# A change to a kernel

A Trainium2 kernel in raw Bass. Each change is traced through the code before it is run; then its result is given, and at the end why.

## The inputs

From the reference program:

~~~python
D_MODEL = 1024
BATCH = 1
SEQ = 1024
DEPTH = 2
CTX_LEN = 256
GRID_W = 64
N_MIXERS = 2
NA_HEADS = 16
NA_HEAD_DIM = D_MODEL // NA_HEADS
NA_WIN_ROWS = 8
NA_WIN_COLS = 16
DIFF_HEADS = 8
DIFF_HEAD_DIM = D_MODEL // (2 * DIFF_HEADS)
ROPE_THETA = 10000.0
Q_BLOCK = 128
N_EXPERTS = 16
N_GROUPS = 4
EXPERTS_PER_GROUP = N_EXPERTS // N_GROUPS
TOP_K = 2
D_EXPERT = 1024
N_MOD = 6
NORM_EPS = 1e-6
N_NA_LAYERS = (DEPTH + 1) // 2
N_DIFF_LAYERS = DEPTH // 2
kernel_name = "hybrid_natten_diffattn_grouped_moe_dit"
_drawn_inputs = setup_inputs
def setup_inputs(seed: int = 0) -> dict:
    key = jax.random.key(seed)
    ks = jax.random.split(key, 19)
    d = D_MODEL
    inv = d ** -0.5
    def normal(k, shape, std):
        return jax.random.normal(k, shape, jnp.float32) * std
    return {
        "x": normal(ks[0], (BATCH, SEQ, d), 1.0),
        "c": normal(ks[1], (BATCH, d), 1.0),
        "ctx": normal(ks[2], (BATCH, CTX_LEN, d), 1.0),
        "c_ctx": normal(ks[3], (d,), 1.0),
        "mod_w": normal(ks[4], (DEPTH, d, N_MOD * d), 0.5 * inv),
        "mod_b": normal(ks[5], (DEPTH, N_MOD * d), 0.02),
        "norm_mix": 1.0 + normal(ks[6], (DEPTH, d), 0.02),
        "norm_ffn": 1.0 + normal(ks[7], (DEPTH, d), 0.02),
        "w_qkv": normal(ks[8], (DEPTH, d, 3 * d), inv),
        "w_o": normal(ks[9], (DEPTH, d, d), inv),
        "na_rpb": normal(ks[10], (N_NA_LAYERS, NA_HEADS, 2 * NA_WIN_ROWS - 1, 2 * NA_WIN_COLS - 1), 0.1),
        "diff_lambda": normal(ks[11], (N_DIFF_LAYERS, 4, DIFF_HEAD_DIM), 0.1),
        "diff_subln": 1.0 + normal(ks[12], (N_DIFF_LAYERS, 2 * DIFF_HEAD_DIM), 0.02),
        "router_w": normal(ks[13], (d, N_EXPERTS), inv),
        "router_b": normal(ks[14], (N_EXPERTS,), 0.01),
        "expert_w_gate": normal(ks[15], (DEPTH, N_EXPERTS, d, D_EXPERT), inv),
        "expert_w_up": normal(ks[16], (DEPTH, N_EXPERTS, d, D_EXPERT), inv),
        "expert_w_down": normal(ks[17], (DEPTH, N_EXPERTS, D_EXPERT, d), D_EXPERT ** -0.5),
        "final_norm": 1.0 + normal(ks[18], (d,), 0.02),
    }
def setup_inputs(seed=0):
    import zlib
    import numpy as np
    out = dict(_drawn_inputs(seed))
    spreads = {}
    factors = {'norm_mix': 3.398, 'na_rpb': 4.908, 'diff_subln': 8.0, 'final_norm': 2.908}
    for name, (base, spread) in spreads.items():
        noise = np.random.default_rng([zlib.crc32(name.encode()), seed]).standard_normal(out[name].shape)
        drawn = base * np.exp(spread * noise) if base else spread * noise
        out[name] = jnp.asarray(drawn.astype(out[name].dtype))
    for name, factor in factors.items():
        out[name] = (out[name] * factor).astype(out[name].dtype)
    return out
~~~

## The kernel

This version passes the check below. Parts that the changes do not touch are left out, as marked.

~~~python
# ... lines 1 to 5 stand in the diff
F32 = mybir.dt.float32
I32 = mybir.dt.int32
ACT = mybir.ActivationFunctionType
ALU = mybir.AluOpType
AX = mybir.AxisListType
P = 128
D = 1024
KD = D // P
SEQ, CTX = 1024, 256
LT, CT = SEQ // P, CTX // P
NT = LT + CT
NTOK = SEQ + CTX
GRID_W = 64
HALF = 512
NMOD = 6
NE, NG, EPG = 16, 4, 4
# ... lines 22 to 29 left out
NEAR = 3 * P
DROWS = 2 * GRID_H - 1
TILES = (NT, LT)
ROOMS = ((144, 320, 296, 232, 200, 160, 152, 144, 144, 144, 136, 128, 128, 128, 128),
# ... lines 34 to 42 stand in the diff
RESTS = tuple(2 * TILES[l] * P // REST[l] + NE for l in range(2))
SLOTS = tuple(SLOT0[l][FIXED] + (RESTS[l] + 1) * P for l in range(2))
NBLOCKS = tuple(n // P for n in SLOTS)
ROOM_MAX = max(max(r) for r in ROOMS)
ROOM0 = max(r[0] for r in ITEMS)
LAM_INIT = 0.8 - 0.6 * math.exp(-0.3 * (2 - 1))
C_ID, C_TRI, C_ONE, C_PERM = 0, 128, 256, 384
# ... lines 50 to 61 left out
def shape_constants():
# ... lines 63 to 86 left out
    c[:, C_RANK:] = np.concatenate([(*o, FIXED) for o in RANKS])
# ... lines 88 to 91 left out
                          (t % GRID_W).astype(np.float32)[:, None] * freq], axis=-1)
    cos, sin = np.cos(ang).T, np.sin(ang).T
# ... lines 94 to 99 stand in the diff
    def then(self, ins):
        ins.then_inc(self.sem, 1)
        self.n += 1
        self.eng.wait_ge(self.sem, self.base + self.n)
# ... lines 104 to 111 left out
def build(nc, a):
    out = a["out"]
    dram = lambda name, shape, dt=F32: nc.dram_tensor(name, shape, dt, kind="Internal").ap()
    mods = dram("mods", [2, 2, NMOD * D])
    toep = dram("toep", [3, BLOCK_W, 16 * DROWS, BLOCK_W])
    h_dram = dram("h_rows", [NTOK, D])
    x_rows = dram("x_rows", [SEQ, D])
    slot_pairs = dram("slot_pairs", [SEQ, 2], I32)
# ... lines 120 to 134 left out
    with top:
# ... lines 136 to 141 left out
        table = sb(top, "table", [P, 64], I32)
# ... lines 143 to 145 left out
        ident = con[:, C_ID:C_ID + P]
# ... lines 147 to 152 left out
        UNIT = 4 * HALF
# ... lines 154 to 229 left out
        EARLY = (("q", 0, 512), ("k", 0, 512), ("q", 512, 512), ("k", 512, 512))
# ... lines 231 to 240 left out
        def mix_norm(l, source, hT, wq, w_in):
            T = NT
            with ExitStack() as c:
                junk = sb(c, "junk", [P, D])
                diag = sb(c, "rstd_diagonal", [P, 2, P])
                s_ss, s_rstd, s_sc, s_x, s_tr, s_eva, s_evd = (sem(c, n) for n in (
# ... lines 247 to 250 left out
                else:
                    YR = 5
# ... lines 253 to 259 left out
                at = lambda u, lag: 0 <= u - lag < T
# ... lines 261 to 347 left out
                def _(pool):
                    def gather(t):
                        if t >= YR:
                            pool.wait_ge(s_x, t - YR + 1)
                        for i in range(2):
                            nc.gpsimd.indirect_dma_start(out=y[:, t % YR, i, :], out_offset=None, in_=ys,
                                                         in_offset=bass.IndirectOffsetOnAxis(slots[:, t, i:i + 1], 0)).then_inc(s_in[t % YR], 16)
# ... lines 355 to 365 left out
        def ffn_norm(l, rw, oT, wo, wo_in, wq):
            T = TILES[l]
            PAIRS = T // 2
            HK = KD // 2
            streams = 2 if T > LT else 1
            with ExitStack() as c:
# ... lines 372 to 387 left out
                s_rows, s_y, s_g, s_x, s_ss, s_rstd, s_sc, s_h, s_tr, s_eva, s_evd, s_rt, s_lp, s_rw, s_ps = (sem(c, n) for n in (
# ... lines 389 to 675 left out
        def neighbourhood(hT, oT, wo_in, wq, w_in):
            with ExitStack() as c:
# ... lines 678 to 688 left out
                T_INT, T_EDGE, T_ALL = 0, NEAR + CTX, 2 * (NEAR + CTX)
# ... lines 690 to 694 left out
                NPIECE, RING = 4 * len(UNITS), 3
# ... lines 696 to 719 left out
                NS = len(order)
                N_INT, N_LAT = 6, LT
# ... lines 722 to 1209 left out
        def differential(hT, oT, wo_in, wq, w_in):
            with ExitStack() as c:
# ... lines 1212 to 1250 left out
                NM, NQK, NROT, NC = len(chunks), 5, 4, 6
# ... lines 1252 to 1318 left out
                def _(pe):
# ... lines 1320 to 1393 left out
                    def group(g, par, first=False, last=False):
                        for t in range(LT):
                            final = last and t == LT - 1
# ... lines 1397 to 1535 left out
                def _(dve):
# ... lines 1537 to 1571 left out
                    def maxima(g, t, which=(0, 1, 2)):
                        at = (g * LT + t) * NC
# ... lines 1574 to 1652 left out
        def load_piece(sp, l, ring, p_in, e, q):
            part = lambda n: a[n].rearrange("l e d f -> (l e d) f")[bass.ds((e + l * NE) * D, D), :].rearrange("(k p) f -> p k f", p=P)
            if q < 4:
                sp.dma_start(ring[:, q, :, 0:256], part("expert_w_gate")[:, :, q * 256:(q + 1) * 256]).then_inc(p_in[q], 16)
                sp.dma_start(ring[:, q, :, 256:512], part("expert_w_up")[:, :, q * 256:(q + 1) * 256]).then_inc(p_in[q], 16)
            else:
                sp.dma_start(ring[:, q], part("expert_w_down")[:, :, (q - 4) * HALF:(q - 3) * HALF]).then_inc(p_in[q], 16)
        def experts(l, ring, p_in, token, gate, xg, s_xg):
# ... lines 1661 to 1687 stand in the diff
                own = sb(c, "item_gate", [P, 2, 1])
                xT = sb(c, "item_xT", [P, KD, CM])
# ... lines 1690 to 1693 left out
                s_ix, s_own, s_part, s_xt, s_xT, s_gu, s_sg, s_a, s_y, s_yT, s_yt, s_yr, s_st, s_go = (sem(c, n) for n in (
# ... lines 1695 to 1700 left out
                if l == 1:
                    at_z = rows[:, 2, HALF:HALF + 4]
                    at_zi = slots[:, LT:NT, :].rearrange("p t i -> p (t i)")
                    flat = lambda q, r: ring[:, q, :, :].rearrange("p k f -> p (k f)")[:, r * D:(r + 1) * D]
                    pair = ((x[:, LT, :], x[:, LT + 1, :]), (yr[:, 1, :], yr[:, 2, :]), (xg[:, 1, :], xg[:, 2, :]),
                            (flat(0, 0), flat(0, 1)), (flat(0, 2), flat(0, 3)), (flat(1, 0), flat(1, 1)), (flat(1, 2), flat(1, 3)),
                            (flat(2, 0), flat(2, 1)))
                    freed = (0, 0, 0, 2, 2, 4, 4, 6)
                    zrow, zjunk = flat(2, 2), flat(2, 3)
                    zpair = (flat(3, 0), flat(3, 1))
# ... lines 1711 to 1719 stand in the diff
                W = T * NE
                NB_ALL = NBLOCKS[l]
                B0, C0 = len(blocks(0)), room(0)
                work = ring[:, 4:6, :, :].rearrange("p q k f -> p (q k f)")
# ... lines 1724 to 1734 left out
                key, rank, room_of, slot0, jump, order = (r(n, NE) for n in ("key", "rank", "room", "slot0", "jump", "order"))
# ... lines 1736 to 1748 left out
                s_sig, s_ch, s_cnt, s_pos, s_tok, s_inv, s_idx, s_inv0, s_idx0, s_twice = (sem(c, n) for n in (
# ... lines 1750 to 1754 left out
                CH_OH, CH_BLK, CH_GATE, CH_FIRST, CH_END, CH_TABLE = [0], [0, 0], [0], [0, 0], [0], [0]
# ... lines 1756 to 1758 left out
                xtb = lambda r, head=False: bank(r % 4 if head else (0, 1, 6, 7)[r % 4])
                rowb = (6, 7, 3)
                count = lambda eng: eng.value_load(nitem[0:1, 0:1], min_val=F + 1, max_val=F + RESTS[l])
                @block.vector
                def _(dve):
# ... lines 1764 to 1827 left out
                    total = bank(7, 256, 256 + NE)
# ... lines 1829 to 1891 left out
                    def item_tables():
                        ch.then(v.tensor_scalar(nitem[:, :], src[:, NE - 1:NE], float(F), None, ALU.add))
                        i3 = cmpt[:, :].rearrange("p (i e) -> p i e", e=NE)
                        ch.then(v.tensor_tensor(i3, bc(con[:, C_IOTA:C_HALF].unsqueeze(2), [P, 64, NE]), bc(src[:, :].unsqueeze(1), [P, 64, NE]), ALU.is_ge))
                        ch.then(v.tensor_reduce(tab[:, :], i3, AX.X, ALU.add))
                        ch.then(v.tensor_copy(table[:, 0:F], order[:, 0:F]))
# ... lines 1898 to 1904 stand in the diff
                        dve.wait_ge(s_xg, 16 * B0)
                        v.tensor_copy(token[:, B0:], TOK[:, B0:]).then_inc(s_idx, 1)
# ... lines 1907 to 1914 left out
                    def take_x(j):
                        m = per_round(j)
                        for r in range(KD // m):
                            dve.wait_ge(s_xt, turned(j) + r + 5)
# ... lines 1919 to 1925 stand in the diff
                        for b, (r0, r1) in enumerate(blocks(j)):
                            r = r1 - r0
                            nc.vector.tensor_scalar(yr[0:r, b, :], rows[0:r, 0, :], gates(j, b, 0, r), None, ALU.mult).then_inc(s_part, 1)
                            dve.wait_ge(s_part, halves(j) + 2 * b + 1)
                            nc.vector.scalar_tensor_tensor(out=yr[0:r, b, :], in0=rows[0:r, 1, :], scalar=gates(j, b, 1, r), in1=yr[0:r, b, :],
                                                           op0=ALU.mult, op1=ALU.add).then_inc(s_part, 1)
                    def gated(j, h, b, r0, r1):
# ... lines 1933 to 1965 left out
                    def last_tokens():
                        ch = Steps(dve, s_zc)
                        v = nc.vector
                        own_token = token[:, LASTB:LASTB + 1]
                        ch.then(v.tensor_scalar(at_zi[:, 0:1], own_token, 3, None, ALU.logical_shift_right))
                        ch.then(v.tensor_scalar(at_zi[:, 1:2], own_token, 7, None, ALU.logical_shift_right))
                        ch.then(v.tensor_copy(at_z[:, 0:1], own_token))
                        ch.then(v.tensor_copy(at_z[:, 1:3], at_zi[:, 0:2]))
                        ch.then(v.scalar_tensor_tensor(out=at_z[:, 3:4], in0=at_z[:, 1:2], scalar=float(GRID_W - BLOCK_W), in1=at_z[:, 0:1],
                                                       op0=ALU.mult, op1=ALU.add))
# ... lines 1976 to 1991 stand in the diff
                            nc.vector.tensor_tensor(pair[t][0], pair[t][0], pair[t][1], ALU.add).then_inc(s_sum, 1)
                            dve.wait_ge(s_sum, t + 1)
                            nc.vector.tensor_tensor(x[:, t, :], x[:, t, :], pair[t][0], ALU.add).then_inc(s_x, 1)
                        def scaled(t):
                            if t == 0:
                                dve.wait_ge(s_nr, 16)
                            dve.wait_ge(s_x, t + 1)
                            dve.wait_ge(s_rs, 2 * t + 2)
# ... lines 2000 to 2007 stand in the diff
                        for b in range(6):
# ... lines 2009 to 2034 left out
                        dve.wait_ge(s_zz, 2)
                        dve.wait_ge(s_zss, 1)
                        dve.wait_ge(s_rs, 2 * LT + 2)
                        nc.vector.scalar_tensor_tensor(out=zrow, in0=zrow, scalar=rstd[:, LT:LT + 1], in1=final_row,
                                                       op0=ALU.mult, op1=ALU.mult).then_inc(s_zo, 1)
                    def item(j):
# ... lines 2041 to 2047 stand in the diff
                            if isinstance(j, int) and j == 0:
                                if b == 0:
                                    marked(0)
                                    item_tables()
                                elif b == 1:
                                    marked(1)
                                elif b == 5:
                                    tables()
# ... lines 2056 to 2066 stand in the diff
                        if l == 0:
                            mixed_rows(j)
                        for h in range(2):
                            if by_rows(j):
                                dve.wait_ge(s_y, j * 8 + 4 * h + 12)
                            else:
                                dve.wait_ge(s_yt, yrows(j) + h + 1)
                            for b, (r0, r1) in enumerate(blocks(j)):
                                m = gated(j, h, b, r0, r1)
                            m.then_inc(s_yr, 1)
                    if l == 1:
# ... lines 2078 to 2090 stand in the diff
                    for v in range(2 - l):
                        sp.dma_start(rows[:, v, :], mods[l, v, 5 * D:6 * D].partition_broadcast(P)).then_inc(s_tok, 16)
                    for q in range(4):
                        if q == 2:
                            sp.wait_ge(s_xg, 16 * B0)
                        load_piece(sp, l, ring, p_in, 0, q)
# ... lines 2097 to 2106 left out
                    with sp.Fori(1, n) as i:
                        e = sp.value_load(table[0:1, bass.ds(i, 1)], min_val=0, max_val=NE - 1)
                        for q in range(6):
                            if q < 4:
                                sp.wait_ge(s_gu, i * 8 + 2 * q + 2)
                            else:
                                sp.wait_ge(s_y, i * 8 + 4 * (q - 4) + 4)
                            load_piece(sp, l, ring, p_in, e, q)
# ... lines 2115 to 2134 stand in the diff
                        pool.wait_ge(s_ix, j - F)
                        index = idx
                    pool.sem_inc(s_go, 1)
                    for n, (r0, r1) in enumerate(blocks(j)):
                        nc.gpsimd.indirect_dma_start(out=xg[0:r1 - r0, n, :], out_offset=None, in_=h_dram,
                                                     in_offset=bass.IndirectOffsetOnAxis(index[0:r1 - r0, n:n + 1], 0)).then_inc(s_xg, 16)
                    pool.wait_ge(s_xg, moved(j + 1))
                @block.gpsimd
                def _(pool):
                    pool.wait_ge(s_idx0, B0)
                    for b, (r0, r1) in enumerate(blocks(0)):
                        nc.gpsimd.indirect_dma_start(out=xg[0:r1 - r0, b, :], out_offset=None, in_=h_dram,
                                                     in_offset=bass.IndirectOffsetOnAxis(token[0:r1 - r0, b:b + 1], 0)).then_inc(s_xg, 16)
                    pool.sem_inc(s_xt, 4)
                    pool.wait_ge(s_idx, 1)
                    for j in range(1, F + 1):
                        gather(pool, j)
                        if l == 1 and j == 1:
                            pool.dma_start(final_row, a["final_norm"].partition_broadcast(P)).then_inc(s_nr, 16)
                            pool.wait_ge(s_zero, 1)
                            pool.dma_start(ys[SLOT0[l][F]:SLOT0[l][F] + P, :], yr[:, 2, :]).then_inc(s_zs, 16)
                        if l == 1 and j == 3:
# ... lines 2157 to 2179 stand in the diff
                                                             in_offset=bass.IndirectOffsetOnAxis(slots[:, t, i:i + 1], 0)).then_inc(s_pair[t], 16)
                        def root(t):
                            nc.gpsimd.tensor_scalar(std[:, t:t + 1], ss[:, t:t + 1], 1.0 / D, EPS, ALU.mult, ALU.add).then_inc(s_rs, 1)
# ... lines 2183 to 2196 stand in the diff
                                for i in range(2):
                                    nc.gpsimd.indirect_dma_start(out=zpair[i], out_offset=None, in_=ys,
                                                                 in_offset=bass.IndirectOffsetOnAxis(at_zi[:, i:i + 1], 0)).then_inc(s_back, 16)
                            pool.wait_ge(s_ss, t + 1)
# ... lines 2201 to 2209 left out
                def _(pe):
# ... lines 2211 to 2263 left out
                    def narrow_item(j):
# ... lines 2265 to 2279 left out
                        pe.wait_ge(s_a, j * 8 + 8)
                        for h in range(2):
                            pe.wait_ge(p_in[4 + h], j * 16 + 16)
                        for f in range(FB):
                            for h in range(2):
                                m = nc.tensor.matmul(bank(4)[side(h)], aT[:, f, 0:NARROW], ring[:, 4 + h, f, :],
# ... lines 2286 to 2323 stand in the diff
                            return narrow_item(j)
                        C = room(j)
                        pe.wait_ge(s_xT, turned(j + 1))
                        for b in range(FB):
                            if b % 2 == 0:
# ... lines 2329 to 2340 stand in the diff
                                    inverted()
                                elif b == 5 and l == 1:
                                    pe.wait_ge(s_ch, CH_GATE[0])
                                    for h in range(2):
                                        m = nc.tensor.matmul(TWICE[h * NARROW:(h + 1) * NARROW, :], ident[:, 0:NARROW], gate[:, 0, :], start=True, stop=True)
                                        if h:
                                            m.then_inc(s_twice, 1)
                        if isinstance(j, int) and j == 0:
# ... lines 2349 to 2359 stand in the diff
                            for b, (r0, r1) in enumerate(blocks(j)):
                                m = nc.tensor.transpose(bank(rowb[b], o, o + P)[0:r1 - r0], yT[:, d % 2, r0:r1], ident)
                            if d % 4 == 3:
                                m.then_inc(s_yt, 1)
# ... lines 2364 to 2370 stand in the diff
                                pe.wait_ge(p_in[4 + h], j * 16 + 16)
                                for f in range(FB):
# ... lines 2373 to 2380 stand in the diff
                            if d % 4 == 0:
                                pe.wait_ge(p_in[4 + d // 4], j * 16 + 16)
                            for f in range(FB):
                                m = nc.tensor.matmul(yb(j, d), ring[:, 4 + d // 4, f, (d % 4) * P:(d % 4 + 1) * P], aT[:, f, 0:C],
                                                     start=f == 0, stop=f == FB - 1)
                            m.then_inc(s_y, 1)
# ... lines 2387 to 2390 left out
                    for j in range(F):
                        item(j)
                    n = count(pe)
# ... lines 2394 to 2400 stand in the diff
                    if OLD:
                        act.sem_inc(s_st, OLD_ST)
                    def narrow_item(j):
                        for n in range(2):
                            act.wait_ge(s_gu, j * 8 + 4 * n + 12)
                            nc.scalar.activation(sg[:, n, 0:2 * P], bank(2 * n, 0, 2 * P), ACT.Silu).then_inc(s_sg, 4)
# ... lines 2407 to 2410 left out
                    def item(j):
                        if narrow(j):
                            return narrow_item(j)
                        C = room(j)
                        for b in range(FB):
                            act.wait_ge(s_gu, j * 8 + b + 9)
                            nc.scalar.activation(sg[:, b % 2, 0:C], gub(j, b, 0), ACT.Silu).then_inc(s_sg, 1)
                        for d in range(0 if by_rows(j) else KD):
                            act.wait_ge(s_y, j * 8 + d + 9)
                            nc.scalar.activation(yT[:, d % 2, 0:C], yb(j, d), ACT.Copy).then_inc(s_yT, 1)
                        act.wait_ge(s_yr, j * 2 + 2)
                        for b, (r0, r1) in enumerate(blocks(j)):
                            act.dma_start(ys[bass.ds(slot(j) + r0, r1 - r0), :], yr[0:r1 - r0, b, :]).then_inc(s_st, 16)
                    m = per_round(0)
                    for q in range(KD // m):
                        act.wait_ge(s_xt, q + 5)
                        nc.scalar.activation(xT[:, q * m:(q + 1) * m, 0:room(0)],
                                             xtb(q, True)[:, 0:m * 256 if m > 1 else room(0)].rearrange("p (k c) -> p k c", k=m)[:, :, 0:room(0)], ACT.Copy).then_inc(s_xT, 1)
                    for j in range(F):
                        item(j)
                    act.wait_ge(s_ch, CH_TABLE[0])
# ... lines 2432 to 2440 stand in the diff
                            nc.scalar.activation(pair[t][1], x[:, t, :], ACT.Square, accum_out=ss[:, t:t + 1]).then_inc(s_ss, 1)
                        for b in range(6):
                            silu(b)
                        for t in range(LT):
                            if t + 6 < FB:
                                silu(t + 6)
# ... lines 2447 to 2453 stand in the diff
        s_xin = [sem(top, f"x_in{n}") for n in range(len(X_LOADS))]
        def load_x(sp, n):
# ... lines 2456 to 2461 left out
        for l in range(2):
# ... lines 2463 to 2472 left out
            with ExitStack() as c:
                ring = sb(c, "expert_ring", [P, 6, KD, HALF])
                p_in = [sem(c, f"piece_in{n}") for n in range(6)]
                token = sb(c, "slot_tokens", [P, NBLOCKS[l]], I32)
                gate = rows[:, 2, 0:2 * NBLOCKS[l]].rearrange("p (v n) -> p v n", v=2)
                xg = sb(c, "gathered", [P, -(-ROOM_MAX // P), D])
                s_xg = sem(c, "x_gathered")
# ... lines 2480 to 2506 left out
~~~

## The check

Each version is built for the chip and then run in the instruction-level simulator with its race detector on. The run must end, and the outputs must be finite and agree with the reference within bounds. A version can fail by a data race, a semaphore race, a deadlock, NaN or inf, wrong values, a read of memory that it has not written, or a refusal by the build. The simulator fills memory that was never written with NaN and refuses most reads of bytes that still belong to an earlier tile.

## Change 1, to the kernel above

~~~diff
--- before.py
+++ after.py
@@ -1,5 +1,6 @@
 import math
 from contextlib import ExitStack
+from dataclasses import dataclass
 import concourse.bass as bass
 import numpy as np
 from concourse import mybir
@@ -34,9 +35,10 @@
          (144, 272, 224, 208, 200, 168, 144, 128, 128, 128, 128, 128, 128, 64, 64))
 NARROW = 64
 FIXED = NE - 1
-FIRST = (FIXED, FIXED - 1)
+FIRST = (FIXED, 6)
 REST = (P, NARROW)
 RANKS = (tuple(range(FIXED)), (0, 1, 13, 2, 14, *range(3, 13)))
+BEHIND = FIXED - FIRST[1]
 ITEMS = tuple(tuple(r[n] for n in o) for r, o in zip(ROOMS, RANKS))
 BLOCKS0 = tuple([sum(-(-m // P) for m in r[:n]) for n in range(NE)] for r in ITEMS)
 SLOT0 = tuple([n * P for n in b] for b in BLOCKS0)
@@ -94,6 +96,14 @@
     trig = np.concatenate([np.tile(cos, (4, 1)), np.concatenate([-sin, sin, -sin, sin])], axis=1)
     tok = np.concatenate([np.arange(NT)[None, :] * P + p[:, None], np.tile(np.arange(P), (P, 1)), np.tile(1 + np.arange(ROOM0), (P, 1))], axis=1)
     return c, np.ascontiguousarray(trig, np.float32), np.ascontiguousarray(tok, np.float32)
+@dataclass(frozen=True)
+class Behind:
+    n: object
+    k: int
+    def __add__(self, m):
+        return Behind(self.n, self.k + m)
+    def __mul__(self, m):
+        return self.n * m + self.k * m
 class Steps:
     def __init__(self, eng, sem, base=0):
         self.eng, self.sem, self.base, self.n = eng, sem, base, 0
@@ -1661,27 +1671,40 @@
             FB = D // P
             CM = ROOM_MAX
             F = FIRST[l]
-            LASTB = BLOCKS0[l][F]
+            LASTB = BLOCKS0[l][FIXED - 1]
             NB = -(-CM // P)
-            room = lambda j: ITEMS[l][j] if isinstance(j, int) and j < F else REST[l]
-            slot = lambda j: SLOT0[l][j] if isinstance(j, int) and j < F else j * P + (SLOT0[l][FIXED] - F * P)
+            def fixed(j):
+                if isinstance(j, Behind):
+                    return F + j.k
+                return j if isinstance(j, int) and j < F else None
+            room = lambda j: REST[l] if fixed(j) is None else ITEMS[l][fixed(j)]
+            slot = lambda j: j * P + (SLOT0[l][FIXED] - F * P) if fixed(j) is None else SLOT0[l][fixed(j)]
             narrow = lambda j: room(j) == NARROW
-            first_block = lambda j: BLOCKS0[l][j] if isinstance(j, int) and j < F else j + (BLOCKS0[l][FIXED] - F)
-            blocks = lambda j: [(n * P, min(room(j), (n + 1) * P)) for n in range(-(-room(j) // P))]
-            per_round = lambda j: 2 if room(j) <= 256 else 1
+            final = lambda j: isinstance(j, Behind) and j.k == BEHIND - 2
+            x0 = lambda j: NARROW if isinstance(j, Behind) and j.k == 0 else 0
+            first_block = lambda j: j + (BLOCKS0[l][FIXED] - F) if fixed(j) is None else BLOCKS0[l][fixed(j)]
+            rows_of = lambda m: [(n * P, min(m, (n + 1) * P)) for n in range(-(-m // P))]
+            blocks = lambda j: rows_of(room(j))
+            rounds = lambda m: KD // 2 if m <= 256 else KD
+            per_round = lambda j: KD // rounds(room(j))
             by_rows = lambda j: room(j) <= P
             def before(amounts, rest):
-                total = [sum(amounts[:n]) for n in range(F + 1)]
-                return lambda j: total[j] if isinstance(j, int) and j <= F else j * rest + (total[F] - F * rest)
-            moved = before([16 * len(blocks(j)) for j in range(F)], 16)
-            stored = before([16 * (2 if narrow(j) else len(blocks(j))) for j in range(F)], 32 if REST[l] == NARROW else 16)
-            narrows = before([int(narrow(j)) for j in range(F)], int(REST[l] == NARROW))
+                total = [sum(amounts[:n]) for n in range(FIXED + 1)]
+                def at(j):
+                    if isinstance(j, Behind):
+                        return j.n * rest + (total[F + j.k] - F * rest)
+                    return total[j] if isinstance(j, int) and j <= F else j * rest + (total[F] - F * rest)
+                return at
+            ahead = lambda amounts, rest: [rest if n == F else m for n, m in enumerate(amounts)]
+            moved = before(ahead([16 * len(rows_of(m)) for m in ITEMS[l]], 16), 16)
+            stored = before([16 * (2 if m == NARROW else len(rows_of(m))) for m in ITEMS[l]], 32 if REST[l] == NARROW else 16)
+            narrows = before([int(m == NARROW) for m in ITEMS[l]], int(REST[l] == NARROW))
             OLD = F if REST[l] == NARROW else 0
             OLD_ST = 32 * OLD
-            halves = before([2 * len(blocks(j)) for j in range(F)], 2)
-            turned = before([KD // per_round(j) for j in range(F)], KD // 2)
-            turned_back = lambda j: sum(0 if by_rows(n) else KD for n in range(j))
-            yrows = lambda j: sum(0 if by_rows(n) else 2 for n in range(j))
+            halves = before([2 * len(rows_of(m)) for m in ITEMS[l]], 2)
+            turned = before(ahead([rounds(m) for m in ITEMS[l]], KD // 2), KD // 2)
+            turned_back = lambda j: sum(0 if m <= P else KD for m in ITEMS[l][:fixed(j)])
+            yrows = lambda j: sum(0 if m <= P else 2 for m in ITEMS[l][:fixed(j)])
             LAST_STEPS = 8
             with ExitStack() as c:
                 idx = sb(c, "item_tokens", [P, 1], I32)
@@ -1711,9 +1734,9 @@
                     same = aT[:, 0, P:2 * P]
                     final_row = rows[:, 1, :]
                     s_pair = [sem(c, f"y_in{n}") for n in range(LT)]
-                    (s_zero, s_zs, s_nr, s_xz, s_zx, s_zxT, s_zc, s_id, s_sum, s_x, s_ss, s_rs, s_h, s_xs, s_out, s_back, s_my, s_zz,
+                    (s_zero, s_zs, s_nr, s_xb, s_bx, s_bxT, s_zc, s_id, s_sum, s_x, s_ss, s_rs, s_h, s_xs, s_out, s_back, s_my, s_zz,
                      s_zss, s_zo, s_fin, s_pz, s_zy) = (sem(c, n) for n in (
-                        "last_zero", "last_cleared", "final_row_in", "last_x_gathered", "last_x_transposed", "last_xT_ready", "last_token_steps",
+                        "last_zero", "last_cleared", "final_row_in", "behind_x_gathered", "behind_x_transposed", "behind_xT_ready", "last_token_steps",
                         "last_tokens_along", "pair_sum", "x_added", "ss_done", "rstd_steps", "out_rows", "x_stored", "out_stored",
                         "last_x_back", "last_shared", "last_x_steps", "last_ss", "last_out", "last_out_stored", "last_slots_in", "last_rows_summed"))
                 T = TILES[l]
@@ -1898,7 +1921,7 @@
                         END = F + RESTS[l] + 1
                         ch.then(v.tensor_scalar(table[:, F:END], tab[:, 0:END - F], float(NE - 1), None, ALU.min))
                         if F < FIXED:
-                            ch.then(v.tensor_copy(table[:, 63:64], order[:, F:FIXED]))
+                            ch.then(v.tensor_copy(table[:, 64 - BEHIND:64], order[:, F:FIXED]))
                         CH_TABLE[0] = ch.n
                     def tables():
                         dve.wait_ge(s_inv, 1)
@@ -1919,7 +1942,7 @@
                             nc.vector.tensor_copy(xT[:, r * m:(r + 1) * m, 0:room(j)],
                                                   xtb(r)[:, 0:m * 256 if m > 1 else room(j)].rearrange("p (k c) -> p k c", k=m)[:, :, 0:room(j)]).then_inc(s_xT, 1)
                     def gates(j, b, n, r):
-                        if isinstance(j, int):
+                        if fixed(j) is not None:
                             return gate[0:r, n, first_block(j) + b:first_block(j) + b + 1]
                         return own[0:r, n, :]
                     def mixed_rows(j):
@@ -1976,16 +1999,17 @@
                         ch.then(v.scalar_tensor_tensor(out=at_z[:, 3:4], in0=at_z[:, 2:3], scalar=float(BLOCK_W - GRID_W * GRID_H), in1=at_z[:, 3:4],
                                                        op0=ALU.mult, op1=ALU.add))
                         ch.then(v.tensor_copy(at_zi[:, 2:3], at_z[:, 3:4]))
-                    def last_columns():
+                    def behind_columns():
                         for r in range(4):
-                            dve.wait_ge(s_zx, r + 1)
-                            nc.vector.tensor_copy(xT[:, 2 * r:2 * r + 2, P:2 * P],
-                                                  xtb(r)[:, 0:512].rearrange("p (k c) -> p k c", k=2)[:, :, 0:P]).then_inc(s_zxT, 1)
+                            dve.wait_ge(s_bx, r + 1)
+                            nc.vector.tensor_copy(xT[:, 2 * r:2 * r + 2, NARROW:NARROW + ITEMS[l][F]],
+                                                  xtb(r)[:, 0:512].rearrange("p (k c) -> p k c", k=2)[:, :, 0:ITEMS[l][F]]).then_inc(s_bxT, 1)
+                    def last_same():
                         dve.wait_ge(s_id, 1)
                         nc.vector.tensor_scalar(same, bank(2, 0, P), at_z[:, 0:1], None, ALU.is_equal).then_inc(s_zc, 1)
-                    def last_item():
+                    def last_item(z):
                         def product(b):
-                            dve.wait_ge(s_sg, n * 8 + b + 1)
+                            dve.wait_ge(s_sg, z * 8 + b + 1)
                             nc.vector.tensor_tensor(aT[:, b, 0:P], sg[:, b % 2, 0:P], bank((b % 2) * 2 + 1, 0, P), ALU.mult).then_inc(s_a, 1)
                         def combined(t):
                             dve.wait_ge(s_pair[t], 32)
@@ -2000,8 +2024,8 @@
                             nc.vector.scalar_tensor_tensor(out=pair[t][0], in0=x[:, t, :], scalar=rstd[:, t:t + 1], in1=final_row,
                                                            op0=ALU.mult, op1=ALU.mult).then_inc(s_h, 1)
                         def gated_rows(h):
-                            dve.wait_ge(s_st, OLD_ST + stored(n))
-                            dve.wait_ge(s_y, n * 8 + 4 * h + 12)
+                            dve.wait_ge(s_st, OLD_ST + stored(z))
+                            dve.wait_ge(s_y, z * 8 + 4 * h + 12)
                             cols = slice(h * HALF, (h + 1) * HALF)
                             nc.vector.scalar_tensor_tensor(out=yr[:, 0, cols], in0=bank(4 + h), scalar=gate[:, 0, LASTB:LASTB + 1],
                                                            in1=rows[:, 0, cols], op0=ALU.mult, op1=ALU.mult).then_inc(s_yr, 1)
@@ -2041,7 +2065,7 @@
                         if narrow(j):
                             return narrow_item(j)
                         C = room(j)
-                        if not isinstance(j, int):
+                        if fixed(j) is None:
                             dve.wait_ge(s_yr, j * 2)
                             nc.vector.tensor_copy(own[:, 0:2 - l, :], gate[:, 0:2 - l, bass.ds(first_block(j), 1)]).then_inc(s_own, 1)
                         for b in range(FB):
@@ -2056,11 +2080,13 @@
                             dve.wait_ge(s_sg, j * 8 + b + 1)
                             nc.vector.tensor_tensor(aT[:, b, 0:C], sg[:, b % 2, 0:C], gub(j, b, 1), ALU.mult).then_inc(s_a, 1)
                         take_x(j + 1)
-                        if l == 1 and j == F - 1:
-                            last_columns()
+                        if l == 1 and isinstance(j, int) and j == F - 1:
+                            behind_columns()
+                        if final(j):
+                            last_same()
                         if l == 1 and len(blocks(j)) > 2:
                             dve.wait_ge(s_zs, 16)
-                        if not isinstance(j, int):
+                        if fixed(j) is None:
                             dve.wait_ge(s_own, j - (F - 1))
                         if not isinstance(j, int) or j:
                             dve.wait_ge(s_st, OLD_ST + stored(j))
@@ -2078,13 +2104,15 @@
                         nc.vector.memset(yr[:, 2, :], 0.0).then_inc(s_zero, 1)
                     for j in range(F):
                         item(j)
-                        if l == 1 and j == F - 2:
-                            last_tokens()
                     n = count(dve)
                     with dve.Fori(F, n) as j:
                         item(j)
                     if l == 1:
-                        last_item()
+                        for k in range(BEHIND - 1):
+                            if k == BEHIND - 2:
+                                last_tokens()
+                            item(Behind(n, k))
+                        last_item(Behind(n, BEHIND - 1))
                 @block.sync
                 def _(sp):
                     sp.dma_start(tok[:, :], a["tokens"]).then_inc(s_tok, 16)
@@ -2115,20 +2143,22 @@
                     if l == 0:
                         sp.wait_ge(s_cols, 64)
                     if l == 1:
-                        e = sp.value_load(table[0:1, 63:64], min_val=0, max_val=NE - 1)
-                        for q in range(6):
-                            if q < 4:
-                                sp.wait_ge(s_gu, n * 8 + 2 * q + 2)
-                            else:
-                                sp.wait_ge(s_y, n * 8 + 4 * (q - 4) + 4)
-                            load_piece(sp, l, ring, p_in, e, q)
+                        for k in range(BEHIND):
+                            i = Behind(n, k)
+                            e = sp.value_load(table[0:1, 64 - BEHIND + k:65 - BEHIND + k], min_val=0, max_val=NE - 1)
+                            for q in range(6):
+                                if q < 4:
+                                    sp.wait_ge(s_gu, i * 8 + 2 * q + 2)
+                                else:
+                                    sp.wait_ge(s_y, i * 8 + 4 * (q - 4) + 4)
+                                load_piece(sp, l, ring, p_in, e, q)
                         for t in range(LT):
                             sp.wait_ge(s_h, t + 1)
                             sp.dma_start(grid_rows(out[0], t), pair[t][0]).then_inc(s_out, 16)
                         sp.wait_ge(s_out, 16 * LT)
                 def gather(pool, j):
                     pool.wait_ge(s_xt, turned(j) + 4)
-                    if isinstance(j, int):
+                    if fixed(j) is not None:
                         index = token[:, first_block(j):first_block(j) + len(blocks(j))]
                     else:
                         nc.gpsimd.tensor_copy(idx[:, :], token[:, bass.ds(first_block(j), 1)]).then_inc(s_ix, 1)
@@ -2157,23 +2187,27 @@
                             pool.dma_start(slot_pairs.rearrange("(t p) i -> p t i", p=P), slots[:, 0:LT, :]).then_inc(s_xs, 16)
                             for t in range(LT):
                                 pool.dma_start(x_rows[t * P:(t + 1) * P, :], x[:, t, :]).then_inc(s_xs, 16)
-                        if l == 1 and j == F - 2:
-                            nc.gpsimd.indirect_dma_start(out=xg[:, 1, :], out_offset=None, in_=h_dram,
-                                                         in_offset=bass.IndirectOffsetOnAxis(token[:, LASTB:LASTB + 1], 0)).then_inc(s_xz, 16)
                     if l == 1:
+                        for b, (r0, r1) in enumerate(rows_of(ITEMS[l][F])):
+                            at = BLOCKS0[l][F] + b
+                            nc.gpsimd.indirect_dma_start(out=xg[0:r1 - r0, 1 + b, :], out_offset=None, in_=h_dram,
+                                                         in_offset=bass.IndirectOffsetOnAxis(token[0:r1 - r0, at:at + 1], 0)).then_inc(s_xb, 16)
+                    pool.wait_ge(s_ch, CH_TABLE[0])
+                    n = count(pool)
+                    with pool.Fori(F, n) as j:
+                        gather(pool, j + 1)
+                    if l == 1:
+                        z = Behind(n, BEHIND - 1)
+                        for k in range(1, BEHIND):
+                            gather(pool, Behind(n, k))
                         pool.wait_ge(s_xs, 16 * (LT + 1))
                         pool.wait_ge(s_zc, 4)
                         nc.gpsimd.indirect_dma_start(out=at_zi[:, 0:2], out_offset=None, in_=slot_pairs,
                                                      in_offset=bass.IndirectOffsetOnAxis(token[:, LASTB:LASTB + 1], 0)).then_inc(s_pz, 16)
                         pool.wait_ge(s_pz, 16)
-                    pool.wait_ge(s_ch, CH_TABLE[0])
-                    n = count(pool)
-                    with pool.Fori(F, n) as j:
-                        gather(pool, j + 1)
-                    if l == 1:
                         def pairs(t):
                             if freed[t]:
-                                pool.wait_ge(s_gu, n * 8 + 8 + freed[t])
+                                pool.wait_ge(s_gu, z * 8 + 8 + freed[t])
                                 pool.sem_inc(s_go, 1)
                             for i in range(2):
                                 nc.gpsimd.indirect_dma_start(out=pair[t][i], out_offset=None, in_=ys,
@@ -2183,14 +2217,13 @@
                             pool.wait_ge(s_rs, 2 * t + 1)
                             nc.gpsimd.tensor_tensor(rstd[:, t:t + 1], std[:, t:t + 1], con[:, C_HALF:C_HALF + 1], ALU.pow).then_inc(s_rs, 1)
                         pool.wait_ge(s_zs, 16)
-                        pool.wait_ge(s_zx, 4)
-                        pool.wait_ge(s_st, OLD_ST + stored(n))
+                        pool.wait_ge(s_st, OLD_ST + stored(z))
                         pool.sem_inc(s_go, 1)
                         for t in range(LT):
                             pairs(t)
                         for t in range(LT):
                             if t == 2:
-                                pool.wait_ge(s_gu, n * 8 + 16)
+                                pool.wait_ge(s_gu, z * 8 + 16)
                                 pool.sem_inc(s_go, 1)
                                 nc.gpsimd.indirect_dma_start(out=zrow, out_offset=None, in_=x_rows,
                                                              in_offset=bass.IndirectOffsetOnAxis(token[:, LASTB:LASTB + 1], 0)).then_inc(s_back, 16)
@@ -2286,38 +2319,41 @@
                                                      start=f == 0, stop=f == FB - 1)
                                 if f == FB - 1:
                                     m.then_inc(s_y, 4)
-                    def last_transposes():
-                        pe.wait_ge(s_xz, 16)
+                    def behind_transposes():
+                        pe.wait_ge(s_xb, 16 * len(rows_of(ITEMS[l][F])))
                         for r in range(4):
                             pe.wait_ge(s_xT, turned(F) + r + 1)
-                            for k in (2 * r, 2 * r + 1):
-                                m = nc.tensor.transpose(xtb(r)[:, (k % 2) * 256:(k % 2) * 256 + P], xg[:, 1, k * P:(k + 1) * P], ident)
-                            m.then_inc(s_zx, 1)
+                            for b, (r0, r1) in enumerate(rows_of(ITEMS[l][F])):
+                                for k in (2 * r, 2 * r + 1):
+                                    o = (k % 2) * 256
+                                    m = nc.tensor.transpose(xtb(r)[:, o + r0:o + r1], xg[0:r1 - r0, 1 + b, k * P:(k + 1) * P],
+                                                            ident[0:r1 - r0, 0:r1 - r0])
+                            m.then_inc(s_bx, 1)
                     def last_along():
                         pe.wait_ge(s_zc, 3)
                         nc.tensor.matmul(bank(2, 0, P), at_z[:, 0:1].to_broadcast([P, P]), ident, start=True, stop=True).then_inc(s_id, 1)
-                    def last_item():
-                        pe.wait_ge(s_xT, turned(n + 1))
+                    def last_item(z):
+                        pe.wait_ge(s_xT, turned(z + 1))
                         for b in range(FB):
                             if b % 2 == 0:
-                                pe.wait_ge(p_in[b // 2], n * 32 + 32)
+                                pe.wait_ge(p_in[b // 2], z * 32 + 32)
                             if b >= 2:
-                                pe.wait_ge(s_a, n * 8 + b - 1)
+                                pe.wait_ge(s_a, z * 8 + b - 1)
                             for w in range(2):
                                 for k in range(KD):
                                     m = nc.tensor.matmul(bank((b % 2) * 2 + w, 0, P), ring[:, b // 2, k, w * 256 + (b % 2) * P:w * 256 + (b % 2 + 1) * P],
-                                                         xT[:, k, P:2 * P], start=k == 0, stop=k == KD - 1)
+                                                         xT[:, k, 0:P], start=k == 0, stop=k == KD - 1)
                             m.then_inc(s_gu, 1)
-                        pe.wait_ge(s_yr, n * 2)
-                        pe.wait_ge(s_a, n * 8 + 8)
+                        pe.wait_ge(s_yr, z * 2)
+                        pe.wait_ge(s_a, z * 8 + 8)
                         for h in range(2):
-                            pe.wait_ge(p_in[4 + h], n * 16 + 16)
+                            pe.wait_ge(p_in[4 + h], z * 16 + 16)
                             for f in range(FB):
                                 m = nc.tensor.matmul(bank(4 + h), aT[:, f, 0:P], ring[:, 4 + h, f, :], start=f == 0, stop=f == FB - 1)
                             m.then_inc(s_y, 4)
                         pe.wait_ge(s_zc, LAST_STEPS)
                         for h in range(2):
-                            pe.wait_ge(s_yr, n * 2 + h + 1)
+                            pe.wait_ge(s_yr, z * 2 + h + 1)
                             nc.tensor.matmul(bank(6 + h), same, yr[:, 0, h * HALF:(h + 1) * HALF], start=True, stop=True).then_inc(s_my, 1)
                     def item(j):
                         if narrow(j):
@@ -2329,12 +2365,12 @@
                                 pe.wait_ge(p_in[b // 2], j * 32 + 32)
                             if b >= 2:
                                 pe.wait_ge(s_a, j * 8 + b - 1)
-                            if b == 1 and isinstance(j, int) and 0 < j < F and len(blocks(j - 1)) > 2:
+                            if b == 1 and fixed(j) and fixed(j) != F and len(rows_of(ITEMS[l][fixed(j) - 1])) > 2:
                                 pe.wait_ge(s_yr, j * 2)
                             for w in range(2):
                                 for k in range(KD):
                                     m = nc.tensor.matmul(gub(j, b, w), ring[:, b // 2, k, w * 256 + (b % 2) * P:w * 256 + (b % 2 + 1) * P],
-                                                         xT[:, k, 0:C], start=k == 0, stop=k == KD - 1)
+                                                         xT[:, k, x0(j):x0(j) + C], start=k == 0, stop=k == KD - 1)
                             m.then_inc(s_gu, 1)
                             if isinstance(j, int) and j == 0:
                                 if b == 3:
@@ -2349,11 +2385,13 @@
                             pe.wait_ge(s_ch, CH_END[0])
                         transposes(j + 1)
                         if l == 1 and isinstance(j, int) and j == F - 1:
-                            last_transposes()
+                            behind_transposes()
                         def back(d):
                             pe.wait_ge(s_yT, turned_back(j) + d + 1)
                             if d == 0:
                                 pe.wait_ge(s_xT, turned(j + 2))
+                                if l == 1 and isinstance(j, int) and j == F - 1:
+                                    pe.wait_ge(s_bxT, 4)
                             if d == 4:
                                 pe.wait_ge(s_yr, j * 2 + 1)
                             o = (d % 4) * P
@@ -2364,7 +2402,7 @@
                         pe.wait_ge(s_a, j * 8 + 8)
                         if not isinstance(j, int) or j:
                             pe.wait_ge(s_yr, j * 2)
-                        if l == 1 and isinstance(j, int) and j == F - 1:
+                        if final(j):
                             last_along()
                         if by_rows(j):
                             for h in range(2):
@@ -2373,8 +2411,7 @@
                                     m = nc.tensor.matmul(bank(4 + h)[0:C], aT[:, f, 0:C], ring[:, 4 + h, f, :],
                                                          start=f == 0, stop=f == FB - 1)
                                 m.then_inc(s_y, 4)
-                            if l == 1 and isinstance(j, int) and j == F - 1:
-                                pe.wait_ge(s_zxT, 4)
+                            if final(j):
                                 pe.wait_ge(s_zc, LAST_STEPS)
                             return
                         for d in range(KD):
@@ -2394,7 +2431,9 @@
                     with pe.Fori(F, n) as j:
                         item(j)
                     if l == 1:
-                        last_item()
+                        for k in range(BEHIND - 1):
+                            item(Behind(n, k))
+                        last_item(Behind(n, BEHIND - 1))
                 @block.scalar
                 def _(act):
                     nc.scalar.activation(sc[:, :], bank(7, 0, W), ACT.Sigmoid).then_inc(s_sig, 1)
@@ -2432,9 +2471,13 @@
                     n = count(act)
                     with act.Fori(F, n) as j:
                         item(j)
+                    end = n
                     if l == 1:
+                        end = Behind(n, BEHIND - 1)
+                        for k in range(BEHIND - 1):
+                            item(Behind(n, k))
                         def silu(b):
-                            act.wait_ge(s_gu, n * 8 + b + 9)
+                            act.wait_ge(s_gu, end * 8 + b + 9)
                             nc.scalar.activation(sg[:, b % 2, 0:P], bank((b % 2) * 2, 0, P), ACT.Silu).then_inc(s_sg, 1)
                         def square(t):
                             act.wait_ge(s_x, t + 1)
@@ -2447,7 +2490,7 @@
                             square(t)
                         act.wait_ge(s_zz, 2)
                         nc.scalar.activation(zjunk, zrow, ACT.Square, accum_out=ss[:, LT:LT + 1]).then_inc(s_zss, 1)
-                    act.wait_ge(s_st, OLD_ST + stored(n))
+                    act.wait_ge(s_st, OLD_ST + stored(end))
                     act.sem_inc(s_go, 1)
         x = sb(top, "x_res", [P, NT, D])
         X_LOADS = ((0, 2), (2, 5), (5, LT), (LT, NT))
~~~

### Trace

1. Hunks in order.
- Import of `dataclass`.
- `FIRST[1]` 14→6, new `BEHIND`=9.
- Class `Behind(n,k)` with `+` and `*`.
- `LASTB`, `fixed`, `room`, `slot`, `x0`, `final`, `rows_of`, and the counters `moved/stored/narrows/halves/turned/turned_back/yrows`.
- Semaphores renamed `s_xb, s_bx, s_bxT`.
- `table` columns 55..63.
- `gates` by `fixed`.
- `behind_columns` (xT columns 64..), `last_same`, `last_item(z)`.
- DVE item and its driver loop.
- SP loads for 9 items; `gather` by `fixed`.
- Pool: behind gather into `xg` blocks 1,2, later gathers, waits on z, the `s_zx` wait removed.
- PE: `behind_transposes`, `last_item(z)` on xT columns 0:128, the b==1 wait, `x0`, the `s_bxT` wait, `final` placement.
- PE and ACT driver loops, final `s_st` wait.

2. Numbers for l=1. `ITEMS[1]` = 144,272,64,224,64,208,200,168,144, then six of 128. Blocks: 2,3,1,2,1,2,2,2,2,1×6. `BLOCKS0` = 0,2,5,6,8,9,11,13,15,17,18,19,20,21,22,23. So `LASTB`=22, `SLOT0[6]`=1408 and `SLOT0[14]`=2816. Order of work: 0..5, rest items 6..n-1, then positions 6..14 as k=0..8.

3. Table space: `RESTS[1]` = 2048/64+16 = 48, so END = 6+49 = 55 and `64 - BEHIND` = 55. The two ranges abut exactly, and `order[:, 6:15]` is 9 wide. SP reads `table[0:1, 55+k]`, which that copy writes.

4. Counters. Rounds for 0..5 are 4,8,4,4,4,4 = 28, so `turned(n)` = 4n+4. `turned(Behind(n,1))` has the index-6 entry replaced by 4, giving 4n+8 = `turned(n+1)`. That matches the spare item n gathered and transposed by the last loop trip. `moved` likewise replaces 32 by 16. `stored` keeps 32 for k=0, which really stores two blocks; `total[6]`=208, so `stored(n)` = 32n+16. The largest index is 15 in a list of 16. These agree with the increments.

5. `yrows(Behind(n,0))` counts 0,1,3,5 = 8 and `turned_back` = 32; rest items add none. For a loop register `fixed` is None and the slice would take everything, but only the non-`by_rows` branch calls it. Closed by `if by_rows(j)`.

6. Do `Behind` objects meet an unsupported operator? The printed `j - F` and `j - (F - 1)` sit behind `fixed(j) is None`. Slots and blocks become plain ints, and `z * 8 + ...` yields an expression. Printed lines are fine; `transposes`, `gub` and `yb` are left out.

7. Behind gather: it writes `xg[:,1]` and `xg[0:72,2]` after `gather(6)` waited `s_xt >= turned(6)+4`, so item 5's transposes have finished. PE waits `s_xb` 32, the full total of two DMAs. Rest gathers touch block 0 only.

8. Is `behind_transposes` safe in its banks? Round r waits `s_xT >= turned(6)+r+1`, so DVE has emptied that bank. Output columns o+0..o+200 stay inside each 256 half. `back(0)` of item 5 waits `s_bxT` 4 before reusing banks 6,7, and the next item's banks 0,1 follow that wait on PE.

9. xT columns 64:264 fit in 320 (`CM`). Rest items write only 0:64. `take_x(Behind(n,1))` writes 0:168, after transposes that follow k=0's gate/up matmuls on PE. Matmuls complete in program order by the Trainium skill's "TensorE: Matmul & The Clock Gate", so the increment covers the reads.

10. SP waits: `i*8+2q+2` is the previous item's b=2q+1, and `p_in` gains 32 (or 16) per item, matching `j*32+32` at n+k. Nine trips keep step. ACT waits use the same scheme.

11. The removed `s_zx` wait guarded `xg[:,1]` before pair 2. Block 1 is last read when k=2 (144) is transposed. `gather(Behind(n,3))` waits for exactly that on the same queue, earlier than `pairs(2)`. Closed by `pool.wait_ge(s_xt, turned(j) + 4)`.

12. `last_tokens` makes 7 steps before k=7 and `last_same` makes the eighth, equal to `LAST_STEPS`. PE's `last_along` needs 3 and comes after all eight `s_a` of k=7, so bank 2 is free. Pool waits for 4 after gather k=8, which needs only k=6's PE work. No cycle. `same` lies in aT columns 128:256, last used by k=2.

13. Which rows does the zero store clear? The unchanged line is `pool.dma_start(ys[SLOT0[l][F]:SLOT0[l][F] + P, :], yr[:, 2, :])`. With F=14 it cleared rows 2816..2943, the slots of the last item, which is never stored to `ys`. With F=6 it clears 1408..1535, position 6's rows, which k=0 later overwrites.

14. Who writes rows 2816..2943 in layer 1 now? `last_item` writes `yr[:,0]` and feeds it through `same` matmuls into banks 6,7, and no ACT item runs for k=8. So nobody does. Yet `pairs(t)` and `zpair` gather `ys` by slot, and a token sent to position 14 has one slot there. The design adds that expert through `same` and needs a zero from `ys`.

15. What do those rows hold? `ys` is named without a layer in `mix_norm` and in `experts`; its declaration is left out, so one tensor is the reading. In layer 0, blocks before item 10 sum to 2+3+3+7×2 = 22, and item 10 (room 136) stores rows 2816..2951. All 128 rows are finite layer-0 results. Rows of `zrow` for position 14's tokens thus gain an unrelated gated expert row, and those rows make the final output. A rank-12 expert has tens of tokens out of 1024, each off by about one expert contribution.

16. Would that first appear as a race? The layer-0 stores finished long before (ACT waits `s_st` at its end). The 1408 zero store is ordered ahead of item 1's yr block 2 by `dve.wait_ge(s_zs, 16)`, and so ahead of k=0's store. No race comes from it.

17. Weighing: counters, banks and buffers close. The misplaced clear is certain on every schedule and gives finite stale addends. The forecast is wrong values; the residual doubt is the size of the error against the bound and the unseen `ys` declaration.

Verdict before the run: it gives wrong values (chance of passing: 7 in 100).

### Result

The version failed with a data race.

~~~text
RaceCondition: Single-core race (core 0)
READ(item_tokens) without proper synchronization with prior op WRITE(item_tokens) which is Pool instruction #169, but this READ is only synchronized with Pool instructions through #140.
Prior Instruction I-7994 :  PL TensorCopy wait:S[x_transposed]>=72 out=[dt.int32@item_tokens_set:[[1, 128], [1, 1]]] in=[dt.int32@slot_tokens_set+28:[[65, 128], [1, 1]]]  update:S[item_tokens_set]++1
Current Instruction I-7999 :  PL DMACopy out=[dt.float32@gathered_set:[[3072, 128], [1, 1024]]] in=[dt.float32@h_rows_set:[[1024, 1280], [1, 1024]], dt.int32@item_tokens_set:[[1, 128], [1, 1]], R[Pool_last_index_7997]] queue=qPoolDynamic mode=Copy oob_is_err=True cce_op=AluOpType.bypass single_packet=False ant_dge_precooked=False  update:S[x_gathered]+=16
~~~

## Trying a fix

The message pairs Pool's copy into `item_tokens` with the indirect DMA reading it. The copy's wait, `x_transposed` >= 72, and offset 28 in a 65-column `slot_tokens` fit `gather(pool, 15)` in layer 0: `turned(15)` is 13*4 + 2*8 = 68 and `first_block(15)` is 28. The change replaced `isinstance(j, int)` by `fixed(j) is not None`, and `fixed(F)` is None, so `gather(F)` takes the `idx` branch. There `pool.wait_ge(s_ix, j - F)` waits for 0 while the copy makes it 1; every later wait is one short too. Layer 1 has the same slip at `gather(6)`. The repair sends every build-time position, `F` included, to `token` directly, which restores the loop's count. Another unadjusted use of `F`, found in steps 13 to 15, is the zero store: it must clear position `FIXED - 1`.

~~~diff
--- before.py
+++ after.py
@@ -2159,5 +2159,5 @@
                 def gather(pool, j):
                     pool.wait_ge(s_xt, turned(j) + 4)
-                    if fixed(j) is not None:
+                    if isinstance(j, (int, Behind)):
                         index = token[:, first_block(j):first_block(j) + len(blocks(j))]
                     else:
@@ -2183,5 +2183,5 @@
                             pool.dma_start(final_row, a["final_norm"].partition_broadcast(P)).then_inc(s_nr, 16)
                             pool.wait_ge(s_zero, 1)
-                            pool.dma_start(ys[SLOT0[l][F]:SLOT0[l][F] + P, :], yr[:, 2, :]).then_inc(s_zs, 16)
+                            pool.dma_start(ys[SLOT0[l][FIXED - 1]:SLOT0[l][FIXED - 1] + P, :], yr[:, 2, :]).then_inc(s_zs, 16)
                         if l == 1 and j == 3:
                             pool.dma_start(slot_pairs.rearrange("(t p) i -> p t i", p=P), slots[:, 0:LT, :]).then_inc(s_xs, 16)
~~~

`gather(F)` now reads block 28 or 23 of `token` without a copy, and the first loop trip waits for 1 after the first increment, so each index DMA follows its own copy. `Behind` positions give plain integer blocks as before. The zero store clears rows 2816 to 2943, which no layer 1 item stores. The remaining risk is in layer 1, which the first fault hid: wide items directly beside narrow ones, and waits in the left-out `narrow_item` and `transposes`. A pass is somewhat likelier than not. Chance of passing: 66 in 100.

The patched version passed the check.

The pass confirms the branch cure: index DMAs for integer `F` read `token` directly, and each loop copy is matched by its wait; it was not run on a chip. It keeps the change. The zero-store hunk was not tested alone, so "it must clear position `FIXED - 1`" is a reading of the code, with `ys`'s declaration left out: neither its need nor a wrong value from the old rows is proven.

## Why change 1 failed

The deciding rule comes from the message, and the Trainium skill's "GPSIMD Engine Reference" agrees: consecutive Pool instructions are no barrier between Q7 cores, so a Pool instruction that reads partitions which a different core wrote in the one before needs a wait that cannot pass before the writer's completion increment. The simulator asked for the same order between the copy and the indirect DMA that reads its indices. Before the change, `isinstance(j, int)` kept every integer position, F included, off the `idx` path. The failing version was not run on a chip.

The trace in hindsight. Step 6 asked too little. It cleared `j - F` for `Behind` objects because it "sit[s] behind `fixed(j) is None`", and did not ask which positions give None. But `return j if isinstance(j, int) and j < F else None` gives None for integer F as well as for a loop register, and `for j in range(1, F + 1):` passes it. Step 7 even mentioned `gather(6)` in layer 1 without asking which branch it took, and no step took layer 0's gathers through the new test, where the race was reported. Step 17's "counters, banks and buffers close" was therefore false: the `s_ix` count and the `idx` buffer did not close.

Steps 13 to 15 and 17 called the clear at `ys[SLOT0[l][F]:SLOT0[l][F] + P, :]` misplaced and forecast wrong values from it. The failing run ended in the race instead, and the patched version moves the clear together with the branch repair. So no printed run shows whether the old clear fails the check, whether the stale addend stays within the bounds, or whether an unseen line removes it. The recounted counters of steps 3 to 5 hold.

To carry over. When a type test such as `isinstance(j, int)` is replaced by a range helper, run the boundary value (here j = F) through every branch, in both layers. Evaluate each wait there: a threshold of 0 orders nothing, and an extra increment leaves later waits one short.
